# A change to a kernel

A Trainium2 kernel in raw Bass. Each change is traced through the code before it is run; then its result is given, and at the end why.

## The inputs

From the reference program:

~~~python
D_MODEL = 1024
BATCH = 1
SEQ = 1024
DEPTH = 1
CHUNK = 64
HEAD_DIM = 64
NORM_EPS = 1e-6
SB_HEADS = 4
SB_BLOCK = 128
SWA_HEADS = 4
SWA_KV_HEADS = 2
SWA_GROUP = SWA_HEADS // SWA_KV_HEADS
SWA_WINDOW = 128
SWA_WINDOW_CHUNKS = SWA_WINDOW // CHUNK
GLA_HEADS = 4
GLA_DK = 64
GLA_DV = 128
GLA_GATE_RANK = 16
GLA_GATE_TAU = 16.0
SB_W = SB_HEADS * HEAD_DIM
SWA_QW = SWA_HEADS * HEAD_DIM
SWA_KVW = SWA_KV_HEADS * HEAD_DIM
GLA_KW = GLA_HEADS * GLA_DK
GLA_VW = GLA_HEADS * GLA_DV
MIX_W = SB_W + SWA_QW + GLA_VW
IN_SPLITS = (SB_W, SB_W, SB_W, SWA_QW, SWA_KVW, SWA_KVW, GLA_KW, GLA_KW, GLA_VW, GLA_VW, GLA_GATE_RANK)
IN_W = sum(IN_SPLITS)
PEER_HEADS = 8
PEER_KEYS = 128
PEER_EXPERTS = PEER_KEYS * PEER_KEYS
PEER_DQ = 256
PEER_TOPK = 16
PEER_TOKEN_BLOCK = 128
kernel_name = "hybrid_sb_swa_gla_peer_trunk"
F32 = jnp.float32
_drawn_inputs = setup_inputs
def setup_inputs(seed: int = 0) -> dict:
    key = jax.random.key(seed)
    ks = jax.random.split(key, 20)
    n = jax.random.normal
    L, D = DEPTH, D_MODEL
    return {
        "x": n(ks[0], (BATCH, SEQ, D), F32),
        "c": n(ks[1], (BATCH, D), F32),
        "w_ada": n(ks[2], (L, D, 6 * D), F32) * (0.3 * D ** -0.5),
        "b_ada": n(ks[3], (L, 6 * D), F32) * 0.01,
        "g_norm_mix": 1.0 + 0.02 * n(ks[4], (L, D), F32),
        "w_in": n(ks[5], (L, D, IN_W), F32) * D ** -0.5,
        "g_q": 1.0 + 0.02 * n(ks[6], (L, HEAD_DIM), F32),
        "g_k": 1.0 + 0.02 * n(ks[7], (L, HEAD_DIM), F32),
        "sinks": 0.5 * n(ks[8], (L, SWA_HEADS), F32),
        "w_gla_a": n(ks[9], (L, GLA_GATE_RANK, GLA_KW), F32) * GLA_GATE_RANK ** -0.5,
        "b_gla_a": 0.01 * n(ks[10], (L, GLA_KW), F32),
        "g_mix_out": 1.0 + 0.02 * n(ks[11], (L, MIX_W), F32),
        "w_out": n(ks[12], (L, MIX_W, D), F32) * MIX_W ** -0.5,
        "g_norm_ffn": 1.0 + 0.02 * n(ks[13], (L, D), F32),
        "w_peer_q": n(ks[14], (L, D, PEER_HEADS * PEER_DQ), F32) * D ** -0.5,
        "peer_keys": n(ks[15], (L, 2, PEER_KEYS, PEER_DQ // 2), F32) * (PEER_DQ // 2) ** -0.5,
        "peer_u": n(ks[16], (L, PEER_EXPERTS, D), F32) * D ** -0.5,
        "peer_v": n(ks[17], (L, PEER_EXPERTS, D), F32),
    }
def setup_inputs(seed=0):
    import zlib
    import numpy as np
    out = dict(_drawn_inputs(seed))
    spreads = {}
    factors = {'b_ada': 3.414,
     'g_norm_mix': 6.988,
     'g_q': 8.0,
     'g_k': 8.0,
     'sinks': 8.0,
     'w_gla_a': 3.623,
     'b_gla_a': 64.0,
     'g_mix_out': 21.594,
     'g_norm_ffn': 26.198}
    for name, (base, spread) in spreads.items():
        noise = np.random.default_rng([zlib.crc32(name.encode()), seed]).standard_normal(out[name].shape)
        drawn = base * np.exp(spread * noise) if base else spread * noise
        out[name] = __import__('jax').numpy.asarray(drawn.astype(out[name].dtype))
    for name, factor in factors.items():
        out[name] = (out[name] * factor).astype(out[name].dtype)
    return out
~~~

## The kernel

This version passes the check below. Parts that the changes do not touch are left out, as marked.

~~~python
from contextlib import ExitStack
import numpy as np
import concourse.bass as bass
from concourse import mybir
F32 = mybir.dt.float32
F32R = mybir.dt.float32r
BF16 = mybir.dt.bfloat16
U32 = mybir.dt.uint32
ALU = mybir.AluOpType
ACT = mybir.ActivationFunctionType
AX = mybir.AxisListType
LINE = 512
P = 128
T = 1024
NT = T // P
D = 1024
KD = D // P
HALF = 512
EPS = 1e-6
HD = 64
H = 4
DV = 128
CHUNK = 64
NC = T // CHUNK
RANK = 16
TAU = 16.0
PH = 8
KEYS = 128
TOPK = 16
NEG = -1.0e30
SOFT_LINEAR = 30.0
NFM = 8
TMW = 256
NTM = 7
TM_SBV, TM_SWQ, TM_SWK, TM_SWV, TM_GV, TM_GG = 0, 256, 512, 640, 768, 1280
QKG = 6
SWA_ORDER = (0, 2, 1, 3)
NA = 4
NB_TILES = NT - NA
TA = NA * P
TBD = NB_TILES * P
PICKS = P * NA
class Steps:
    def __init__(self, eng, sem):
        self.eng, self.sem, self.n = eng, sem, 0
    def link(self, ins):
        self.n += 1
        ins.then_inc(self.sem, 1)
        self.eng.wait_ge(self.sem, self.n)
# ... lines 50 to 59 left out
def allocators(nc, ctx):
    def sb(name, shape, dt=F32):
        return ctx.enter_context(nc.sbuf_tensor(name, shape, dt, align_bytes=LINE if dt is F32R else 32))
    def ps(name, shape, dt=F32):
        return ctx.enter_context(nc.psum_tensor(name, shape, dt))
    def sem(name):
        TAKEN.append(nc.alloc_semaphore(name))
        return TAKEN[-1]
    return sb, ps, sem
class Norm:
    def __init__(self, nc, ctx, k, src, which, hi, lo, tag):
        sb, ps, sem = allocators(nc, ctx)
        self.nc, self.k, self.src, self.which, self.hi, self.lo = nc, k, src, which, hi, lo
        self.x = sb(tag + "x", [P, 4, D])
        self.square = sb(tag + "square", [P, D])
        self.ssq = sb(tag + "ssq", [P, NT])
        self.std = sb(tag + "std", [P, NT])
# ... lines 77 to 88 stand in the diff
        return parts[n // per][:, :, n % per * P:(n % per + 1) * P]
    def load(self, sp, n):
        if n >= 4:
            sp.wait_ge(self.normed, n - 3)
        sp.dma_start(self.x[:, n % 4], self.src[n * P:(n + 1) * P, :]).then_inc(self.x_in[n % 4], 16)
    def deviation(self, act, n):
# ... lines 95 to 97 left out
        self.nc.scalar.activation(self.square[:], self.x[:, n % 4], ACT.Square,
                                  accum_out=self.ssq[:, n:n + 1]).then_inc(self.ssq_ready, 1)
        act.wait_ge(self.ssq_ready, n + 1)
# ... lines 101 to 108 stand in the diff
        dve.wait_ge(self.std_ready, n + 1)
        dve.wait_ge(self.x_in[n % 4], 16 * (n // 4 + 1))
        self.nc.vector.reciprocal(self.rstd[:, n:n + 1], self.std[:, n:n + 1]).then_inc(self.rstd_ready, 1)
        dve.wait_ge(self.rstd_ready, n + 1)
        if n >= 2:
# ... lines 114 to 136 stand in the diff
        mm.then_inc(self.turned_ready, 1)
    def on_scalar(self, act):
        self.deviation(act, 0)
        self.deviation(act, 1)
        for n in range(NT):
# ... lines 142 to 158 stand in the diff
        HJ = KD // 2
        BUF = 4
        c_raw = sb("c_raw", [P, KD])
        c_sig = sb("c_sig", [P, KD])
        c_act = k.c_act
        c_rep = sb("c_rep", [P, KD, P])
        b_col, g_col = k.b_col, k.g_col
        w = sb("w_ada_half", [P, BUF, KD, HALF])
# ... lines 167 to 222 stand in the diff
                norm.prepare(dve)
                dve.wait_ge(c_in, 16)
# ... lines 225 to 232 stand in the diff
                    dve.wait_ge(row_ready, i + 1)
                    nc.vector.tensor_tensor(masked[:], row[:, i].rearrange("p (j c) -> p j c", j=HJ),
                                            k.ident[:].unsqueeze(1).to_broadcast([P, HJ, P]),
                                            ALU.mult).then_inc(row_taken, 1)
                    dve.wait_ge(row_taken, i + 1)
                    s.link(nc.vector.tensor_reduce(column[:], masked[:], AX.X, ALU.add))
                    if m == 0:
                        s.link(nc.vector.tensor_tensor(k.shift[:, 0, js], column[:], b_col[:, m, js], ALU.add))
                    else:
# ... lines 242 to 260 stand in the diff
        HJ = KD // 2
        BUFS = 4
        late = [(m, h) for m in (2, 5, 4, 3) for h in range(2)]
        LAST = len(late) * KD
        ada = [raw[:, b // 2, KD * P + b % 2 * HALF:KD * P + (b % 2 + 1) * HALF] for b in range(BUFS)]
        part = [wide_row[:, b * HALF:(b + 1) * HALF] for b in range(2)]
        decay = wide_row[:, 0:2 * NC].rearrange("p (g n) -> p g n", g=2)
        def spare(at):
            return tm[:, :, at:at + P]
# ... lines 270 to 275 stand in the diff
            return a.rearrange("p (t c) -> p t c", c=P)
        column = k.late_column
# ... lines 278 to 308 stand in the diff
                def load_late(i):
                    m, h = late[i]
                    for kk in range(KD):
                        n = KD * i + kk
                        if n >= BUFS:
                            sp.wait_ge(ada_used, n - BUFS + 1)
                        src = d["w_ada"][kk * P:(kk + 1) * P, m * D + h * HALF:m * D + (h + 1) * HALF]
                        sp.dma_start(ada[n % BUFS], src).then_inc(ada_in[n % BUFS], 16)
# ... lines 317 to 326 stand in the diff
                    if 1 <= n <= len(late):
                        load_late(n - 1)
            @block.scalar
            def _(act):
                def logs(g):
                    act.wait_ge(capped, g + 1)
                    s.link(nc.scalar.activation(soft[g], soft[g], ACT.Exp))
                    nc.scalar.activation(soft[g], soft[g], ACT.Ln, bias=1.0).then_inc(soft_ready, 1)
                def exponentials(g):
                    act.wait_ge(cum_ready, g + 1)
                    nc.scalar.activation(soft[g], cum[g], ACT.Exp, scale=1.0 / TAU).then_inc(e_ready, 1)
                    nc.scalar.activation(pre[g], cum[g], ACT.Exp, scale=-1.0 / TAU).then_inc(e_ready, 1)
                    ends = cum[g].rearrange("p t (n c) -> p t n c", c=CHUNK)[:, :, :, CHUNK - 1]
                    nc.scalar.activation(decay[:, g].rearrange("p (t n) -> p t n", t=NT), ends, ACT.Exp,
                                         scale=1.0 / TAU).then_inc(e_ready, 1)
                s = Steps(act, act_vec)
                load_exp_and_ln(nc)
                for n, (kind, j, wide) in enumerate(jobs):
# ... lines 345 to 352 stand in the diff
                        if n == LOG_AT:
                            logs(g)
                        if n == EXP_AT:
                            if g == 0:
# ... lines 357 to 362 stand in the diff
                def accumulate(i):
                    if i >= 2:
                        dve.wait_ge(row_ready, i - 1)
                    for kk in range(KD):
                        n = KD * i + kk
                        dve.wait_ge(ada_in[n % BUFS], 16 * (n // BUFS + 1))
# ... lines 369 to 371 left out
                        else:
                            dve.wait_ge(ada_used, n)
                            last = nc.vector.scalar_tensor_tensor(part[i % 2], ada[n % BUFS], c, part[i % 2],
                                                                  ALU.mult, ALU.add)
                        last.then_inc(ada_used, 1)
                def take(i):
                    m, h = late[i]
                    which, js, at = m // 3, slice(h * HJ, (h + 1) * HJ), slice(h * HALF, (h + 1) * HALF)
# ... lines 380 to 385 stand in the diff
                        nc.vector.tensor_tensor(k.shift[:, which, js], k.b_col[:, m, js], row[:, 0:HJ],
                                                ALU.subtract).then_inc(row_taken, 1)
                    else:
                        s.link(nc.vector.tensor_tensor(column[:], k.b_col[:, m, js], row[:, 0:HJ], ALU.subtract))
                        nc.vector.scalar_tensor_tensor(k.scale[:, which, js], column[:], 1.0, k.g_col[:, which, js],
                                                       ALU.add, ALU.mult).then_inc(row_taken, 1)
# ... lines 392 to 408 left out
                def scale_q_and_k(g):
                    dve.wait_ge(e_ready, 3 * g + 3)
                    q, key = tiles(fm[:, 4 + g]), tiles(fm[:, 6 + g])
                    nc.vector.scalar_tensor_tensor(q, q, float(HD) ** -0.5, soft[g], ALU.mult, ALU.mult).then_inc(q_scaled, 1)
                    nc.vector.tensor_tensor(key, key, pre[g], ALU.mult).then_inc(k_scaled, 1)
                for n, (kind, j, wide) in enumerate(jobs):
# ... lines 415 to 422 stand in the diff
                        take(n - 2)
                    if n < len(late):
# ... lines 425 to 430 left out
                        if n == SCALE_AT:
                            scale_q_and_k(g)
# ... lines 433 to 438 stand in the diff
                def late_rows(i):
                    m, h = late[i]
                    row = out[:, (i + 1) % 2, 3 * HALF:4 * HALF]
                    pe.wait_ge(ada_used, KD * (i + 1))
# ... lines 443 to 450 left out
                    mm.then_inc(row_ready, 1)
                def gate_rows(g):
                    if g == 0:
                        pe.wait_ge(gate_in, 48)
                        pe.wait_ge(evacuated, 1)
                    for h in range(2):
                        if g:
# ... lines 458 to 467 stand in the diff
                    if n >= 2:
                        pe.wait_ge(evacuated, n - 1)
                    wh = whi[:, n % 2, 0:KD * wide].rearrange("p (k c) -> p k c", k=KD)
                    wl = wlo[:, 0:KD * wide].rearrange("p (k c) -> p k c", k=KD)
                    if kind == "tm":
                        for t in range(NT):
                            at = slice(t * P, (t + 1) * P)
                            low_weights_last = [(hi, wh), (lo, wh)] * KD + [(hi, wl)] * KD
                            for i, (a, b) in enumerate(low_weights_last):
                                if t == 0 and i == 2 * KD:
                                    pe.wait_ge(lo_ready, n + 1)
# ... lines 479 to 484 stand in the diff
                            for i, (a, b) in enumerate([(wh, hi), (wh, lo)] * KD + [(wl, hi)] * KD):
                                if s == 0 and i == 2 * KD:
                                    pe.wait_ge(lo_ready, n + 1)
                                kk = i // 2 if i < 2 * KD else i - 2 * KD
                                mm = nc.tensor.matmul(out[0:wide, n % 2, at], a[:, kk], b[:, kk, at],
# ... lines 490 to 495 stand in the diff
    REST = slice(H * HD, D)
    SQRT_AT = NT + 1
# ... lines 498 to 503 left out
    with ExitStack() as ctx:
        sb, ps, sem = allocators(nc, ctx)
# ... lines 506 to 517 left out
        q_scaled, z_ready, capped, e_ready, l_ready, p_ready, run_ready, logw_ready, w_ready, pv_done, o_out, vec, \
            squared, summed, rooted, rstd_ready, head_summed, head_rooted, scaled, eps_ready = \
            map(sem, ("q_scaled", "z_ready", "capped", "e_ready", "l_ready", "p_ready", "run_ready", "logw_ready",
                      "w_ready", "pv_done", "o_out", "sb_vec", "sb_squared", "sb_summed", "sb_rooted", "sb_rstd_ready",
                      "sb_head_summed", "sb_head_rooted", "sb_scaled", "sb_eps_ready"))
        with nc.Block(no_gpsimd_drain=True) as block:
            @block.sync
            def _(sp):
                w_out.load(sp, 0, w_out.first[0])
                clear.part(sp, 1)
                clear.done(sp)
# ... lines 529 to 573 left out
            def _(dve):
# ... lines 575 to 592 left out
                def head_out(h):
                    src = out[:, h % 2].rearrange("p (t c) -> p t c", t=NT)
                    at = slice(h * HD, (h + 1) * HD)
                    dve.wait_ge(pv_done, NT * (h + 1))
                    nc.vector.tensor_copy(o[:, :, at], src).then_inc(o_out, 1)
# ... lines 598 to 637 left out
            def _(pool):
# ... lines 639 to 644 left out
                def scale(m, part):
# ... lines 646 to 716 left out
        sb, ps, sem = allocators(nc, ctx)
        bias = sb("sw_bias", [P, H, W2])
# ... lines 719 to 724 left out
        shifted = sb("sw_shifted", [P, 2, H])
# ... lines 726 to 730 left out
        raw = ps("sw_raw", [P, H, W2])
        turned = ps("sw_turned", [P, 2 * H, P])
# ... lines 733 to 745 left out
            def _(sp):
                sp.dma_start(bias[:], d["swa_bias"]).then_inc(sw_in, 16)
                sp.dma_start(sinks[:], d["sinks_rep"]).then_inc(sw_in, 16)
                sp.dma_start(k.mix_gain[:], d["g_mix_rep"]).then_inc(gain_in, 16)
            @block.gpsimd
            def _(pool):
                pool.wait_ge(gain_in, 16)
                pool.wait_ge(sig_ready, 1)
                for t in range(NT):
                    part = tm[:, t, TM_GG:TM_GG + H * DV]
                    nc.gpsimd.tensor_tensor(part, part, sig[:, t], ALU.mult).then_inc(silu_ready, 1)
                    pool.wait_ge(silu_ready, t + 1)
                    nc.gpsimd.tensor_tensor(part, part, k.mix_gain[:, D - H * DV:D], ALU.mult)
# ... lines 759 to 859 left out
        sb, ps, sem = allocators(nc, ctx)
# ... lines 861 to 886 left out
            def _(sp):
                for dst, name in ((near, "gla_near"), (gains, "qk_gain_rep")):
                    sp.dma_start(dst[:], d[name]).then_inc(gl_in, 16)
                clear.part(sp, 0)
# ... lines 891 to 1007 left out
def split_in_place(nc, ctx, name, shape, side="left"):
    start = -(-nc.sbuf_base // LINE) * LINE
    raw = ctx.enter_context(nc.sbuf_tensor(name, shape, F32, side=side, align_bytes=LINE))
# ... lines 1011 to 1013 left out
    PIECES = 8
    def __init__(self, nc, ctx, scratch):
        self.nc, self.scratch = nc, scratch
        sb, _, sem = allocators(nc, ctx)
        self.zeros = sb("clear_zeros", [P, TBD])
        self.zero_ready, self.cleared = sem("clear_zero_ready"), sem("clear_cleared")
# ... lines 1020 to 1024 left out
        for piece in range(which * self.PIECES, (which + 1) * self.PIECES):
# ... lines 1026 to 1030 left out
    def __init__(self, d, first, arrived):
        self.d, self.first, self.arrived = d, first, arrived
    def load(self, sp, half, dst):
        sp.dma_start(dst[:], self.d["w_out"][:, half * HALF:(half + 1) * HALF]
                     .rearrange("(k p) n -> p k n", p=P)).then_inc(self.arrived[half], 16)
def project_out_and_norm(nc, k, d, o, w_out, x1, his, los, load_ahead):
    with ExitStack() as ctx:
        sb, ps, sem = allocators(nc, ctx)
        SLOTS = 3
        PIECES = 4
        KQ = KD // PIECES
        hi = sb("po_hi", [P, 2, KD, P], F32R)
        lo = sb("po_lo", [P, 2, KD, P], F32R)
        second, second_low = split_in_place(nc, ctx, "po_w_second", [P, KD, HALF])
        raw, wlo = (w_out.first[0], second), (w_out.first[1], second_low)
        whi = sb("po_whi", [P, 2, KD, HALF], F32R)
# ... lines 1047 to 1049 left out
        turned = ps("po_turned", [P, 2, KD, P])
# ... lines 1051 to 1062 left out
        def columns(parts, t):
            return parts[t // NA][:, :, t % NA * P:(t % NA + 1) * P]
# ... lines 1065 to 1070 left out
            def _(sp):
                w_out.load(sp, 1, raw[1])
                for t in range(NT):
                    if t >= SLOTS:
                        sp.wait_ge(lo2_ready, t - SLOTS + 1)
                    sp.dma_start(slot(t), rows(d["x"], t)).then_inc(x_in[t % SLOTS], 16)
                load_ahead(sp)
# ... lines 1078 to 1082 left out
                def split_low(t):
                    pool.wait_ge(hi2_ready, t + 1)
                    nc.gpsimd.tensor_tensor(columns(los, t), blocks(t), columns(his, t).bitcast(F32),
                                            ALU.subtract).then_inc(lo2_ready, 1)
# ... lines 1087 to 1138 left out
                def split_low(t):
                    dve.wait_ge(hi_ready, t + 1)
                    if t >= 2:
                        dve.wait_ge(y_ready, ends[t - 2] + 1)
                    nc.vector.tensor_tensor(lo[:, t % 2], turned[:, t % 2], hi[:, t % 2].bitcast(F32),
                                            ALU.subtract).then_inc(lo_ready, 1)
# ... lines 1145 to 1152 left out
                def normalise(t):
                    dve.wait_ge(std_ready, t + 1)
                    nc.vector.reciprocal(rstd[:, t:t + 1], std[:, t:t + 1]).then_inc(rstd_ready, 1)
                    dve.wait_ge(rstd_ready, t + 1)
                    nc.vector.tensor_scalar(slot(t), o[:, t], rstd[:, t:t + 1], None, ALU.mult).then_inc(normed, 1)
                def modulate(t):
                    dve.wait_ge(turned2_ready, t + 1)
                    for j in range(KD):
                        last = nc.vector.tensor_scalar(blocks(t)[:, j], turned2[:, j], k.scale[:, 1, j:j + 1],
                                                       k.shift[:, 1, j:j + 1], ALU.mult, ALU.add)
                    last.then_inc(full_ready, 1)
# ... lines 1164 to 1185 left out
                def turn(t):
                    if t >= 2:
                        pe.wait_ge(lo_ready, t - 1)
                    for j in range(KD):
                        mm = nc.tensor.transpose(turned[:, t % 2, j], o[:, t, j * P:(j + 1) * P], k.ident[:])
                    mm.then_inc(turned_ready, 1)
# ... lines 1192 to 1220 left out
PER_HEAD = 12
# ... lines 1222 to 1224 left out
        sb, ps, sem = allocators(nc, ctx)
        self.nc, self.src, self.hi, self.lo, self.acts = nc, d["peer_u"], hi, lo, acts
# ... lines 1227 to 1233 left out
    def load(self, sp, n, c):
        src = self.src[n] if isinstance(n, int) else self.src[bass.ds(n, 1)].rearrange("a p k i -> (a p) k i")
        sp.dma_start(self.u[:, c], src).then_inc(self.u_in[c], 16)
# ... lines 1237 to 1244 left out
        dst = self.acts[n] if isinstance(n, int) else self.acts[bass.ds(n, 1)].rearrange("a i t -> (a i) t")
# ... lines 1246 to 1254 left out
    def split_low(self, dve, n, c, first):
        dve.wait_ge(self.uhi_ready, n + 1)
        if not first:
            dve.wait_ge(self.dots_ready, n - 1)
        for kk in (slice(0, KD // 2), slice(KD // 2, KD)):
            last = self.nc.vector.scalar_tensor_tensor(self.ulo[:, c, kk], self.uhi[:, c, kk].bitcast(F32), -1.0,
                                                       self.u[:, c, kk], ALU.mult, ALU.add)
        last.then_inc(self.ulo_ready, 1)
# ... lines 1263 to 1266 left out
        for kk in range(KD):
# ... lines 1268 to 1271 left out
        for kk in range(KD):
# ... lines 1273 to 1280 left out
class ExpertInputs:
    def __init__(self, nc, ctx, d):
        sem = allocators(nc, ctx)[2]
        def sb(name, shape, dt=F32):
            return ctx.enter_context(nc.sbuf_tensor(name, shape, dt, side="right", align_bytes=LINE if dt is F32R else 32))
# ... lines 1286 to 1294 left out
        src = self.d["peer_u"][n] if isinstance(n, int) else \
# ... lines 1296 to 1298 left out
        src = self.d["peer_v"][n] if isinstance(n, int) else \
# ... lines 1300 to 1306 left out
        for kk in (slice(0, KD // 2), slice(KD // 2, KD)):
# ... lines 1308 to 1314 left out
    def __init__(self, nc, ctx, d):
        sb, ps, sem = allocators(nc, ctx)
        self.d = d
        self.raw, self.keys, self.iota = sb("ro_raw", [P, 2, KD, P]), sb("ro_keys", [P, 2, KEYS]), sb("ro_iota", [P, TOPK])
        self.w_in, self.const_in = nc.alloc_semaphore("ro_w_in"), nc.alloc_semaphore("ro_const_in")
    def load(self, sp):
        sp.dma_start(self.raw[:], self.d["w_peer_q"][0]).then_inc(self.w_in, 16)
        sp.dma_start(self.keys[:], self.d["peer_keys_T"]).then_inc(self.const_in, 16)
        sp.dma_start(self.iota[:], self.d["iota_rep"][:, 0:TOPK]).then_inc(self.const_in, 16)
# ... lines 1324 to 1331 left out
        sb, ps, sem = allocators(nc, ctx)
# ... lines 1333 to 1337 left out
        before = sb("ro_before", [P, NB_TILES, TOPK])
        dense_place = sb("ro_dense_place", [P, P, NB_TILES], U32)
        raw, keys, iota, w_in, const_in = inputs.raw, inputs.keys, inputs.iota, inputs.w_in, inputs.const_in
        whi = sb("ro_whi", [P, 2, KD, P], F32R)
        wlo = sb("ro_wlo", [P, 2, KD, P], F32R)
# ... lines 1343 to 1358 left out
        shifted = sb("ro_shifted", [P, NT, TOPK])
# ... lines 1360 to 1613 left out
                def link(ins):
                    links[0] += 1
                    ins.then_inc(vec, 1)
                    dve.wait_ge(vec, links[0])
                    dve.nop(nofuse=True)
# ... lines 1619 to 1643 left out
def experts(nc, k, d, hi, lo, total, scratch, acts, sparse, x1, result, stream):
# ... lines 1645 to 1647 left out
    HELD = NY // 4
# ... lines 1649 to 1651 left out
    with ExitStack() as ctx:
        sb, ps, sem = allocators(nc, ctx)
# ... lines 1654 to 1657 left out
        whi = sb("ex_whi", [P, 2, 2, TBD], F32R)
        wlo = sb("ex_wlo", [P, 2, 2, TBD], F32R)
# ... lines 1660 to 1679 left out
        which = sparse.row[:].rearrange("p q t -> p (q t)")
# ... lines 1681 to 1688 left out
        with nc.Block(no_gpsimd_drain=True) as block:
# ... lines 1690 to 1787 left out
            def _(act):
# ... lines 1789 to 1791 left out
                def multiply(s, b, j, first):
                    i, h = j // 2, j % 2
                    act.wait_ge(row_in[i], 16 * s + 16)
                    act.wait_ge(pick_weighted, s + 1)
                    if not first or j >= 2:
                        act.wait_ge(row_added, 2 * PER * s + j - 1)
                    nc.scalar.activation(prod[:, h], ring[:, i, h * HALF:(h + 1) * HALF], ACT.Copy,
                                         scale=present[:, b, i:i + 1]).then_inc(prod_ready, 1)
# ... lines 1800 to 1828 left out
            def _(dve):
# ... lines 1830 to 1834 left out
                def add(s, n, first):
                    dst = total[:, NA + (HELD + n) // 2, n % 2 * HALF:(n % 2 + 1) * HALF]
# ... lines 1837 to 1857 left out
                def add_row(s, j, first):
# ... lines 1859 to 1863 left out
                    else:
                        dve.wait_ge(row_added, 2 * PER * s + j - 2 * NA + 1)
                        nc.vector.tensor_tensor(total[:, t, at], total[:, t, at], prod[:, h], ALU.add).then_inc(row_added, 1)
# ... lines 1867 to 1905 left out
                def finish(t):
# ... lines 1907 to 1916 left out
                    nc.vector.tensor_tensor(total[:, t], total[:, t], ring[:, t], ALU.add).then_inc(result_ready, 1)
# ... lines 1918 to 1930 left out
class Sparse:
    def __init__(self, nc, ctx):
        def sb(name, shape, dt=F32):
            return ctx.enter_context(nc.sbuf_tensor(name, shape, dt, side="right"))
        self.token = sb("sp_token", [P, NA])
        self.row = sb("sp_row", [P, P, NA], U32)
        self.place = sb("sp_place", [P, P, NA], U32)
        self.gate = sb("sp_gate", [P, P, NA])
def trunk(nc, d, out):
# ... lines 1940 to 1942 left out
    acts = nc.dram_tensor("act_scratch", [KEYS, P, TA], F32)
    with ExitStack() as ctx:
        sb, ps, sem = allocators(nc, ctx)
        k = Kept()
        k.ident = sb("ident", [P, P])
        k.shift, k.scale = sb("shift", [P, 2, KD]), sb("scale", [P, 2, KD])
        k.gate2 = sb("gate2", [P, D])
        with ExitStack() as mix:
            def sbm(name, shape, dt=F32):
                return mix.enter_context(nc.sbuf_tensor(name, shape, dt, side="right"))
# ... lines 1953 to 1956 left out
            with ExitStack() as parts:
                sbp = allocators(nc, parts)[0]
                k.neg_tri, k.neg_ones, k.sb_far, k.sb_near = (sbp(n, [P, P]) for n in names[1:])
                constants = tuple(zip((k.ident, k.neg_tri, k.neg_ones, k.sb_far, k.sb_near), names))
# ... lines 1961 to 1971 stand in the diff
                k.mix_gain = sbp("mix_gain", [P, D])
                w_out = OutWeights(d, split_in_place(nc, mix, "w_out_first", [P, KD, HALF], "right"), [sem(f"w_out_arrived{s}") for s in range(2)])
                sliding_window(nc, k, d, tm, o)
                stick_breaking(nc, k, d, fm, tm, o, w_out, clear)
# ... lines 1976 to 1990 left out
def _layout(inputs):
# ... lines 1992 to 1997 left out
    w_in = x["w_in"][0]
# ... lines 1999 to 2010 left out
    bias = np.where(((chunk_gap == 0) | (chunk_gap == 1))[:, None, :], -slopes[None, :, None] * dist[:, None, :], NEG)
# ... lines 2012 to 2049 left out
~~~

## The check

Each version is built for the chip and then run in the instruction-level simulator with its race detector on. The run must end, and the outputs must be finite and agree with the reference within bounds. A version can fail by a data race, a semaphore race, a deadlock, NaN or inf, wrong values, a read of memory that it has not written, or a refusal by the build. The simulator fills memory that was never written with NaN and refuses most reads of bytes that still belong to an earlier tile.

## Change 1, to the kernel above

~~~diff
--- before.py
+++ after.py
@@ -77,12 +77,11 @@
         self.rstd = sb(tag + "rstd", [P, NT])
         self.eps = sb(tag + "eps", [P, 1])
         self.xn = sb(tag + "xn", [P, 2, D])
-        self.full = sb(tag + "full", [P, 2, KD, P])
         self.turned = ps(tag + "turned", [P, 2, KD, P])
         self.x_in = [sem(tag + f"x_in{b}") for b in range(4)]
-        (self.ssq_ready, self.std_ready, self.rstd_ready, self.normed, self.turned_ready, self.full_ready,
+        (self.ssq_ready, self.std_ready, self.rstd_ready, self.normed, self.turned_ready,
          self.hi_ready, self.lo_ready, self.eps_ready) = map(
-            sem, [tag + n for n in ("ssq_ready", "std_ready", "rstd_ready", "normed", "turned_ready", "full_ready",
+            sem, [tag + n for n in ("ssq_ready", "std_ready", "rstd_ready", "normed", "turned_ready",
                                     "hi_ready", "lo_ready", "eps_ready")])
     def columns(self, parts, n):
         per = NT // len(parts)
@@ -101,8 +100,8 @@
         self.nc.scalar.activation(self.std[:, n:n + 1], self.ssq[:, n:n + 1], ACT.Sqrt, bias=self.eps[:, 0:1],
                                   scale=1.0 / D).then_inc(self.std_ready, 1)
     def split_high(self, act, n):
-        act.wait_ge(self.full_ready, n + 1)
-        self.nc.scalar.activation(self.columns(self.hi, n), self.full[:, n % 2], ACT.Copy).then_inc(self.hi_ready, 1)
+        act.wait_ge(self.turned_ready, n + 1)
+        self.nc.scalar.activation(self.columns(self.hi, n), self.turned[:, n % 2], ACT.Copy).then_inc(self.hi_ready, 1)
     def prepare(self, dve):
         self.nc.vector.memset(self.eps[:], EPS).then_inc(self.eps_ready, 1)
     def normalise(self, dve, n):
@@ -114,23 +113,14 @@
             dve.wait_ge(self.turned_ready, n - 1)
         self.nc.vector.tensor_scalar(self.xn[:, n % 2], self.x[:, n % 4], self.rstd[:, n:n + 1], None,
                                      ALU.mult).then_inc(self.normed, 1)
-    def modulate(self, dve, n):
-        dve.wait_ge(self.turned_ready, n + 1)
-        if n >= 2:
-            dve.wait_ge(self.lo_ready, n - 1)
-        for j in range(KD):
-            last = self.nc.vector.tensor_scalar(self.full[:, n % 2, j], self.turned[:, n % 2, j],
-                                                self.k.scale[:, self.which, j:j + 1],
-                                                self.k.shift[:, self.which, j:j + 1], ALU.mult, ALU.add)
-        last.then_inc(self.full_ready, 1)
-    def split_low(self, pool, n):
-        pool.wait_ge(self.hi_ready, n + 1)
-        self.nc.gpsimd.tensor_tensor(self.columns(self.lo, n), self.full[:, n % 2],
+    def split_low(self, dve, n):
+        dve.wait_ge(self.hi_ready, n + 1)
+        self.nc.vector.tensor_tensor(self.columns(self.lo, n), self.turned[:, n % 2],
                                      self.columns(self.hi, n).bitcast(F32), ALU.subtract).then_inc(self.lo_ready, 1)
     def turn(self, pe, n):
         pe.wait_ge(self.normed, n + 1)
         if n >= 2:
-            pe.wait_ge(self.full_ready, n - 1)
+            pe.wait_ge(self.lo_ready, n - 1)
         for j in range(KD):
             mm = self.nc.tensor.transpose(self.turned[:, n % 2, j], self.xn[:, n % 2, j * P:(j + 1) * P],
                                           self.k.ident[:])
@@ -142,17 +132,16 @@
             if n + 2 < NT:
                 self.deviation(act, n + 2)
             self.split_high(act, n)
-    def on_vector(self, dve):
-        self.normalise(dve, 0)
-        self.normalise(dve, 1)
-        for n in range(NT):
-            self.modulate(dve, n)
-            if n + 2 < NT:
-                self.normalise(dve, n + 2)
-    def on_gpsimd(self, pool):
-        for n in range(NT):
-            self.split_low(pool, n)
-def adaln_and_norm(nc, k, d, constants, hi, lo):
+class InWeights:
+    def __init__(self, nc, ctx, d, raw):
+        sem = allocators(nc, ctx)[2]
+        self.d, self.raw, self.arrived = d, raw, [sem("w_in_arrived0"), sem("w_in_arrived1")]
+        self.jobs = [("lr", 0, RANK)] + [("fm", j, P) for j in range(NFM)] + [("tm", j, TMW) for j in range(NTM)]
+    def load(self, sp, n):
+        kind, j, wide = self.jobs[n]
+        src = self.d["w_in_lr"] if kind == "lr" else self.d["w_in_fm" if kind == "fm" else "w_in_tm"][j]
+        sp.dma_start(self.raw[:, n % 2, 0:KD * wide], src).then_inc(self.arrived[n % 2], 16)
+def adaln_and_norm(nc, k, d, constants, hi, lo, w_in):
     with ExitStack() as ctx:
         sb, ps, sem = allocators(nc, ctx)
         norm = Norm(nc, ctx, k, d["x"], 0, (hi,), (lo,), "n1_")
@@ -167,56 +156,59 @@
         masked = sb("ada_masked", [P, HJ, P])
         column = sb("ada_column", [P, HJ])
         row = ps("mod_row", [P, BUF, HALF])
-        w_in = [sem(f"ada_w_in{b}") for b in range(BUF)]
+        ada_in = [sem(f"ada_w_in{b}") for b in range(BUF)]
         const_in, c_in, small_in, c_sig_ready, c_ready, row_ready, row_taken, vec = map(sem, (
             "const_in", "ada_c_in", "ada_small_in", "c_sig_ready", "c_ready", "mod_row_ready", "mod_row_taken",
             "ada_vec"))
         halves = [(m, h) for m in (1, 0) for h in range(2)]
+        PIECES = [[(0, KD)]] * 3 + [[(0, HJ), (HJ, KD)]]
         with nc.Block() as block:
             @block.sync
             def _(sp):
                 def load_half(i):
                     m, h = halves[i]
                     src = d["w_ada"][:, m * D + h * HALF:m * D + (h + 1) * HALF].rearrange("(k p) n -> p k n", p=P)
-                    sp.dma_start(w[:, i % BUF], src).then_inc(w_in[i % BUF], 16)
+                    for x, y in PIECES[i]:
+                        sp.dma_start(w[:, i, x:y], src[:, x:y]).then_inc(ada_in[i], 16)
                 sp.dma_start(c_raw[:], d["c_col"]).then_inc(c_in, 16)
-                load_half(0)
+                norm.load(sp, 0)
                 for dst, name in constants:
                     sp.dma_start(dst[:], d[name]).then_inc(const_in, 16)
                 for dst, name in ((b_col, "b_ada_col"), (g_col, "g_norm_col")):
                     sp.dma_start(dst[:], d[name]).then_inc(small_in, 16)
-                for which, dst in enumerate((k.gate1, k.gate2)):
-                    sp.dma_start(dst[:], d["b_gate_rep"][:, which]).then_inc(small_in, 16)
+                for n in range(1, 4):
+                    norm.load(sp, n)
+                load_half(0)
+                for n in range(4, NT):
+                    norm.load(sp, n)
                 load_half(1)
                 load_half(2)
-                norm.load(sp, 0)
+                w_in.load(sp, 0)
+                w_in.load(sp, 1)
                 load_half(3)
-                for n in range(1, NT):
-                    norm.load(sp, n)
             @block.scalar
             def _(act):
                 act.wait_ge(c_in, 16)
                 nc.scalar.activation(c_sig[:], c_raw[:], ACT.Sigmoid).then_inc(c_sig_ready, 1)
                 norm.on_scalar(act)
-            @block.gpsimd
-            def _(pool):
-                norm.on_gpsimd(pool)
             @block.tensor
             def _(pe):
                 def multiply(i):
-                    pe.wait_ge(w_in[i], 16)
-                    for kk in range(KD):
-                        mm = nc.tensor.matmul(row[:, i], c_rep[:, kk], w[:, i, kk],
-                                              start=kk == 0, stop=kk == KD - 1)
+                    for piece, (x, y) in enumerate(PIECES[i]):
+                        pe.wait_ge(ada_in[i], 16 * (piece + 1))
+                        for kk in range(x, y):
+                            mm = nc.tensor.matmul(row[:, i], c_rep[:, kk], w[:, i, kk],
+                                                  start=kk == 0, stop=kk == KD - 1)
                     mm.then_inc(row_ready, 1)
+                pe.wait_ge(const_in, 16 * len(constants))
+                for n in range(NT - 3):
+                    norm.turn(pe, n)
                 pe.wait_ge(c_ready, 1)
-                for i in range(4):
+                multiply(0)
+                for n in range(NT - 3, NT):
+                    norm.turn(pe, n)
+                for i in range(1, 4):
                     multiply(i)
-                pe.wait_ge(const_in, 16 * len(constants))
-                norm.turn(pe, 0)
-                for n in range(NT):
-                    if n + 1 < NT:
-                        norm.turn(pe, n + 1)
             @block.vector
             def _(dve):
                 s = Steps(dve, vec)
@@ -225,8 +217,6 @@
                 dve.wait_ge(c_sig_ready, 1)
                 s.link(nc.vector.tensor_tensor(c_act[:], c_raw[:], c_sig[:], ALU.mult))
                 nc.vector.tensor_copy(c_rep[:], c_act[:].unsqueeze(2).to_broadcast([P, KD, P])).then_inc(c_ready, 1)
-                dve.wait_ge(small_in, 64)
-                dve.wait_ge(const_in, 16 * len(constants))
                 def take(i):
                     m, h = halves[i]
                     js = slice(h * HJ, (h + 1) * HJ)
@@ -242,19 +232,21 @@
                         s.link(nc.vector.tensor_tensor(column[:], column[:], b_col[:, m, js], ALU.add))
                         s.link(nc.vector.scalar_tensor_tensor(k.scale[:, 0, js], column[:], 1.0,
                                                               g_col[:, 0, js], ALU.add, ALU.mult))
-                for i in range(3):
-                    take(i)
                 norm.normalise(dve, 0)
                 norm.normalise(dve, 1)
-                take(3)
                 for n in range(NT):
-                    norm.modulate(dve, n)
+                    norm.split_low(dve, n)
                     if n + 2 < NT:
                         norm.normalise(dve, n + 2)
-def project_in(nc, k, d, hi, lo, fm, tm, wide_row):
+                dve.wait_ge(small_in, 32)
+                dve.wait_ge(const_in, 16 * len(constants))
+                for i in range(4):
+                    take(i)
+def project_in(nc, k, d, hi, lo, fm, tm, wide_row, w_in):
     with ExitStack() as ctx:
         sb, ps, sem = allocators(nc, ctx)
-        raw = sb("w_in_raw", [P, 2, KD * TMW])
+        raw, jobs, w_arrived = w_in.raw, w_in.jobs, w_in.arrived
+        bias = sb("w_in_bias", [P, 1])
         whi = sb("w_in_hi", [P, 2, KD * TMW], F32R)
         wlo = sb("w_in_lo", [P, KD * TMW], F32R)
         out = ps("w_in_out", [P, 2, 2048])
@@ -270,6 +262,11 @@
         pre, soft, cum = ([spare(at), spare(at + P)] for at in (TM_GV, TM_GV + 2 * P, TM_GG))
         fresh, lr = spare(TM_GG + 2 * P)[:, 0], spare(TM_GG + 3 * P)[0:RANK]
         wa, ba = tm[0:RANK, 0, TM_SBV:TM_SBV + 2 * P], tm[:, 1, TM_SBV:TM_SBV + 2]
+        bias_row = wide_row[:, TMW:2 * TMW]
+        def shifted(n):
+            if jobs[n][0] == "tm":
+                return wide_row[:, (2 + n % 2) * TMW:(3 + n % 2) * TMW]
+            return tm[:, 0, TM_SWQ + n % 2 * P:TM_SWQ + n % 2 * P + jobs[n][2]]
         ADD_AT, LOG_AT, SCAN_AT, EXP_AT, SCALE_AT = 3, 5, 9, 10, 11
         assert SCALE_AT <= NFM + 1 + TM_GV // TMW
         def tiles(a):
@@ -278,31 +275,36 @@
         ada_in = [sem(f"late_w_in{b}") for b in range(BUFS)]
         ada_used, row_ready, row_taken, vec, act_vec = map(sem, (
             "late_w_used", "late_row_ready", "late_row_taken", "late_vec", "gl_act_vec"))
-        w_arrived = [sem("w_in_arrived0"), sem("w_in_arrived1")]
+        gates_in, shifted_ready, bias_ready, bias_taken, pool_vec = map(sem, (
+            "gate_bias_in", "w_in_shifted_ready", "w_in_bias_ready", "w_in_bias_taken", "w_in_pool_vec"))
         hi_ready, lo_ready, done, evacuated, gate_in, pre_ready, pre_taken, capped, soft_ready, cum_ready, e_ready, \
             q_scaled, k_scaled = map(
                 sem, ("w_in_hi_ready", "w_in_lo_ready", "w_in_done", "w_in_evacuated", "gl_gate_in", "gl_pre_ready",
                       "gl_pre_taken", "gl_capped", "gl_soft_ready", "gl_cum_ready", "gl_e_ready", "gl_q_scaled",
                       "gl_k_scaled"))
-        jobs = [("lr", 0, RANK)] + [("fm", j, P) for j in range(NFM)] + [("tm", j, TMW) for j in range(NTM)]
-        def source(kind, j):
-            if kind == "lr":
-                return d["w_in_lr"]
-            return d["w_in_fm" if kind == "fm" else "w_in_tm"][j]
         def evacuate(eng, n, who):
             kind, j, wide = jobs[n]
             if (kind == "tm") != bool(who):
                 return
+            if kind != "tm":
+                eng.wait_ge(bias_ready, n + 1)
+                nc.scalar.activation(bias[0:wide], out[0:wide, (n + 1) % 2, 0:1], ACT.Copy,
+                                     scale=-1.0).then_inc(bias_taken, 1)
             eng.wait_ge(done, n + 1)
+            eng.wait_ge(bias_taken, n + 1)
             if kind == "fm":
-                nc.scalar.activation(fm[:, j], out[:, n % 2, 0:T], ACT.Copy).then_inc(evacuated, 1)
+                nc.scalar.activation(fm[:, j], out[:, n % 2, 0:T], ACT.Identity,
+                                     bias=bias[:, 0:1]).then_inc(evacuated, 1)
             elif kind == "lr":
-                nc.scalar.activation(lr, tiles(out[0:RANK, n % 2, 0:T]), ACT.Copy).then_inc(evacuated, 1)
+                nc.scalar.activation(lr, tiles(out[0:RANK, n % 2, 0:T]), ACT.Identity,
+                                     bias=bias[0:RANK, 0:1]).then_inc(evacuated, 1)
             else:
                 if j == 0:
                     eng.wait_ge(evacuated, n)
-                nc.vector.tensor_copy(tm[:, :, j * TMW:(j + 1) * TMW],
-                                      out[:, n % 2].rearrange("p (t c) -> p t c", t=NT)).then_inc(evacuated, 1)
+                nc.vector.tensor_tensor(tm[:, :, j * TMW:(j + 1) * TMW],
+                                        out[:, n % 2].rearrange("p (t c) -> p t c", t=NT),
+                                        bias_row.unsqueeze(1).to_broadcast([P, NT, TMW]),
+                                        ALU.subtract).then_inc(evacuated, 1)
         with nc.Block(no_gpsimd_drain=True) as block:
             @block.sync
             def _(sp):
@@ -317,10 +319,13 @@
                 for n, (kind, j, wide) in enumerate(jobs):
                     if n >= 2:
                         sp.wait_ge(lo_ready, n - 1)
-                    if kind == "tm":
-                        sp.wait_ge(ada_used, LAST)
-                    sp.dma_start(raw[:, n % 2, 0:KD * wide], source(kind, j)).then_inc(w_arrived[n % 2], 16)
+                        sp.wait_ge(shifted_ready, n - 1)
+                        if kind == "tm":
+                            sp.wait_ge(ada_used, LAST)
+                        w_in.load(sp, n)
                     if n == 1:
+                        for which, dst in enumerate((k.gate1, k.gate2)):
+                            sp.dma_start(dst[:], d["b_gate_rep"][:, which]).then_inc(gates_in, 16)
                         for dst, name in ((wa, "w_gla_a"), (ba, "b_gla_col"), (fresh, "chunk_fresh")):
                             src = d[name][:, 0:P] if dst is fresh else d[name]
                             sp.dma_start(dst, src).then_inc(gate_in, 16)
@@ -345,8 +350,11 @@
                     act.wait_ge(w_arrived[n % 2], 16 * (n // 2 + 1))
                     if n >= 2:
                         act.wait_ge(done, n - 1)
-                    nc.scalar.activation(whi[:, n % 2, 0:KD * wide], raw[:, n % 2, 0:KD * wide],
-                                         ACT.Copy).then_inc(hi_ready, 1)
+                    for kk in range(KD):
+                        at = slice(kk * wide, (kk + 1) * wide)
+                        last = nc.scalar.activation(whi[:, n % 2, at], raw[:, n % 2, at], ACT.Copy,
+                                                    scale=k.scale[:, 0, kk:kk + 1])
+                    last.then_inc(hi_ready, 1)
                     if n >= 1:
                         evacuate(act, n - 1, 0)
                     for g in range(2):
@@ -357,6 +365,24 @@
                                 act.wait_ge(row_ready, len(late))
                             exponentials(g)
                 evacuate(act, len(jobs) - 1, 0)
+            @block.gpsimd
+            def _(pool):
+                s = Steps(pool, pool_vec)
+                for n, (kind, j, wide) in enumerate(jobs):
+                    pool.wait_ge(w_arrived[n % 2], 16 * (n // 2 + 1))
+                    if n >= 2:
+                        pool.wait_ge(bias_ready, n - 1)
+                    if kind == "tm" and j == 0:
+                        pool.wait_ge(row_ready, len(late))
+                    for kk in range(KD):
+                        w, by = raw[:, n % 2, kk * wide:(kk + 1) * wide], k.shift[:, 0, kk:kk + 1]
+                        if kk == 0:
+                            last = nc.gpsimd.tensor_scalar(shifted(n), w, by, None, ALU.mult)
+                        else:
+                            last = nc.gpsimd.scalar_tensor_tensor(shifted(n), w, by, shifted(n), ALU.mult, ALU.add)
+                        if kk < KD - 1:
+                            s.link(last)
+                    last.then_inc(shifted_ready, 1)
             @block.vector
             def _(dve):
                 s = Steps(dve, vec)
@@ -380,6 +406,8 @@
                     row = out[:, (i + 1) % 2, 3 * HALF:4 * HALF]
                     dve.wait_ge(row_ready, i + 1)
                     if m in (2, 5):
+                        if i == 0:
+                            dve.wait_ge(gates_in, 32)
                         gate = (k.gate1, k.gate2)[which][:, at]
                         nc.vector.tensor_tensor(gate, gate, row, ALU.subtract).then_inc(row_taken, 1)
                     elif m == 3:
@@ -415,8 +443,11 @@
                     dve.wait_ge(hi_ready, n + 1)
                     if n >= 1:
                         dve.wait_ge(done, n)
-                    nc.vector.tensor_tensor(wlo[:, 0:KD * wide], raw[:, n % 2, 0:KD * wide],
-                                            whi[:, n % 2, 0:KD * wide].bitcast(F32), ALU.subtract).then_inc(lo_ready, 1)
+                    for kk in range(KD):
+                        at = slice(kk * wide, (kk + 1) * wide)
+                        last = nc.vector.scalar_tensor_tensor(wlo[:, at], raw[:, n % 2, at], k.scale[:, 0, kk:kk + 1],
+                                                              whi[:, n % 2, at].bitcast(F32), ALU.mult, ALU.subtract)
+                    last.then_inc(lo_ready, 1)
                     if n >= 1:
                         evacuate(dve, n - 1, 1)
                     if 2 <= n < len(late) + 2:
@@ -433,6 +464,11 @@
                     if n == SCALE_AT:
                         dve.wait_ge(q_scaled, 2)
                         dve.wait_ge(k_scaled, 2)
+                    if kind == "tm":
+                        dve.wait_ge(bias_ready, n + 1)
+                        if j:
+                            dve.wait_ge(evacuated, n)
+                        nc.vector.tensor_copy(bias_row, out[:, (n + 1) % 2, 0:TMW]).then_inc(bias_taken, 1)
                 evacuate(dve, len(jobs) - 1, 1)
             @block.tensor
             def _(pe):
@@ -458,10 +494,22 @@
                             pe.wait_ge(pre_taken, h + 1)
                         nc.tensor.matmul(out[:, h, 2 * HALF:3 * HALF], wa[:, g * P:(g + 1) * P], lr[:, h * NA:(h + 1) * NA],
                                          start=True, stop=True).then_inc(pre_ready, 1)
+                def shift_product(n):
+                    pe.wait_ge(shifted_ready, n + 1)
+                    if n:
+                        pe.wait_ge(evacuated, n)
+                    if jobs[n][0] == "tm":
+                        nc.tensor.matmul(out[:, (n + 1) % 2, 0:TMW], k.neg_ones[:], shifted(n),
+                                         start=True, stop=True).then_inc(bias_ready, 1)
+                    else:
+                        nc.tensor.matmul(out[0:jobs[n][2], (n + 1) % 2, 0:1], shifted(n), k.neg_ones[:, 0:1],
+                                         start=True, stop=True).then_inc(bias_ready, 1)
                 for n, (kind, j, wide) in enumerate(jobs):
                     if n in (ADD_AT, ADD_AT + 1):
                         gate_rows(n - ADD_AT)
                     pe.wait_ge(hi_ready, n + 1)
+                    if n:
+                        pe.wait_ge(bias_taken, n)
                     if kind == "tm":
                         pe.wait_ge(row_taken, min(n - 2, len(late)))
                         pe.wait_ge(pre_taken, 4)
@@ -479,6 +527,8 @@
                                 kk = i // 2 if i < 2 * KD else i - 2 * KD
                                 mm = nc.tensor.matmul(out[:, n % 2, t * TMW:(t + 1) * TMW], a[:, kk, at], b[:, kk],
                                                       start=i == 0, stop=i == 3 * KD - 1)
+                            if t == NT // 2:
+                                shift_product(n)
                     else:
                         for s in range(2):
                             at = slice(s * HALF, (s + 1) * HALF)
@@ -490,6 +540,8 @@
                                                       start=i == 0, stop=i == 3 * KD - 1)
                             if s == 0 and 1 <= n <= len(late):
                                 late_rows(n - 1)
+                            if s == 0:
+                                shift_product(n)
                     mm.then_inc(done, 1)
 def stick_breaking(nc, k, d, fm, tm, o, w_out, clear):
     units = [(h, j) for h in range(H) for j in range(NT - 1, -1, -1)]
@@ -1961,11 +2013,13 @@
                 with ExitStack() as normed:
                     hi, lo = (normed.enter_context(nc.sbuf_tensor(n, [P, KD, T], F32R, side="right", align_bytes=LINE))
                               for n in ("h_hi", "h_lo"))
-                    adaln_and_norm(nc, k, d, constants, hi, lo)
+                    w_in = InWeights(nc, normed, d, normed.enter_context(
+                        nc.sbuf_tensor("w_in_raw", [P, 2, KD * TMW], F32, side="right")))
+                    adaln_and_norm(nc, k, d, constants, hi, lo, w_in)
                     fm = sbp("fm", [P, NFM, T])
                     tm = sbp("tm", [P, NT, NTM * TMW])
                     wide_row = sbp("wide_row", [P, T])
-                    project_in(nc, k, d, hi, lo, fm, tm, wide_row)
+                    project_in(nc, k, d, hi, lo, fm, tm, wide_row, w_in)
                 o = sbm("mix_out", [P, NT, D])
                 clear = Clear(nc, parts, gates)
                 gated_linear(nc, k, d, fm, tm, wide_row, o, clear)
~~~

### Trace

1. Hunks in order.
- Norm: `full` and `full_ready` go; `split_high` and `split_low` read PSUM `turned`, and `split_low` moves to Vector.
- `InWeights`: holds `raw`, `arrived[2]`, `jobs`, `load`.
- `adaln_and_norm`: `w_in` sems become `ada_in[4]`; new `PIECES`; SP, PE and Vector orders change; the GpSimd block goes; `small_in` total becomes 32.
- `project_in`: `bias`, `bias_row`, `shifted(n)`; sems `gates_in, shifted_ready, bias_ready, bias_taken, pool_vec`; evacuation adds a bias; scaled weight splits per `kk`; GpSimd sums shift × weight; PE `shift_product`.
- trunk: `w_in_raw` is right-side, allocated before `adaln_and_norm`.

2. Norm PSUM. `turned` takes 2·8·128·4 = 8 KiB, 4 banks; `mod_row` takes the other 4. Is a turned bank overwritten early? `turn(n)` waits `lo_ready, n - 1`, so for n=2 it waits 1, split_low(0). split_low(0) waits `hi_ready, 1`, so the Scalar read precedes the Vector read. Only one input of the subtract is in PSUM. Moving it off GpSimd was required, since the Trainium skill's PSUM page bars GpSimd from PSUM. Closed.

3. adaLN progress. SP: c_raw, x0, constants, small, x1..x3, half 0, x4..x7, halves 1 and 2, w_in 0 and 1, half 3. Load 4 waits `normed` 1 and load 7 waits 4. PE does turns 0..4 after `const_in`, with no need of `c_ready`; Vector does normalise 0,1, then split_low(n), normalise(n+2). normalise(3) follows split_low(1), which needs turn(1). Nothing needs half 0 before x4. After turn 4, PE takes multiply(0), then turns 5..7, whose x loads do not depend on it. Vector's `take(0)` comes after all splits, and `multiply(1..3)` need no take. No cycle.

4. `PIECES[3] = [(0, 4), (4, 8)]`. `load_half(3)` issues two DMAs back to back, each `.then_inc(ada_in[3], 16)`, with no wait between. PE runs, for piece 0, `pe.wait_ge(ada_in[3], 16)` and then reads `w[:, 3, 0..3]`; for piece 1 it waits 32. Can 16 be reached without piece 0 landed? Both DMAs have P=128 outermost, so each spreads over 16 engines that add 1 apiece. Ten engines of the first and six of the second also give 16. The DMA page of the Trainium skill states this case: with two DMAs in flight on one semaphore, a wait for 16·(k+1) can pass before DMA k has landed, and completion is not FIFO per issuing engine.

5. Does anything else order piece 0 before PE reads it? PE's preceding waits are on `ada_in[0]`, `ada_in[1]`, `ada_in[2]`, `normed`, `lo_ready`, `const_in` and `c_ready`; none comes after piece 0. SP does no wait between the two. The 16 wait is therefore one that increments of either DMA can meet, and the reads of `w[:, 3, 0:4]` hang on it. Halves 0..2 have one DMA each and are sound. `const_in` and `small_in` are waited at their full totals. `x_in[n % 4]` never has two loads in flight: load n waits for the normalise that consumed n-4. The suspicion stands.

6. `w_in.arrived` across blocks. Jobs 0 and 1 use different sems. Job 2 adds to arrived[0] after `lo_ready, 1` and `shifted_ready, 1`; Vector's low split follows hi_ready, so both the Scalar and GpSimd waits for 16 have passed. Sound. Whether the unseen TAKEN handling clears anything between blocks is in left-out lines.

7. Raw overlap. Jobs 0..8 use columns 0:1024; the late slots use 1024:2048. tm loads wait `ada_used` 64. Closed.

8. `shifted(n)`. For n<9 it is `tm[:, 0, 256..512]`, away from `wa` (0:256) and the spares (768 up). For tm, n=9 uses wide_row 768:1024 and n=10 uses 512:768. Those are `part[1]`; GpSimd waits `row_ready` 8 first. Reuse waits `bias_ready, n - 1`, job n-2's product. Each accumulation step is linked. `bias_row` is 256:512 in `part[0]`; Vector writes it after `bias_ready` 10, later than late_rows(7) on PE. `decay` is 0:32. Closed.

9. Product and bias. Job n's product writes bank 0 of half (n+1)%2 after `evacuated, n`. Job n itself uses half n%2; late rows use bank 3 and gate rows bank 2. Job n+1 waits `bias_taken, n+1` before overwriting that bank. At n=0 the writes are `out[0:16, 1, 0:1]`, and Scalar reads them after `bias_ready` 1. Rewriting `bias` at n+1 follows bias_ready n+2, hence evacuated n+1. Incrementers of `bias_taken` change from Scalar (job 8) to Vector (job 9), ordered by evacuated 9 before product 9. Signs: the product is −b; Scalar negates and adds; Vector subtracts. Both give +b.

10. Deadlock trips. n=5: Scalar evacuates job 4 before `logs`, so PE product(5) can pass. n=9: Scalar evacuates 8, PE product(9) runs, Vector copies bias_row after its scans. n=10: Vector evacuates 9 before waiting bias_ready 11. n=15: the same pattern, then the final evacuate. No cycle.

11. Gates: two DMAs, `gates_in` waited at 32 before take(0), the first gate use. `late` updates only index 1 of shift and scale, so GpSimd and Scalar reads of index 0 are safe.

12. Space in `project_in`, printed tiles: left 512+128+4096+2048+32768+57344+4096 = 100992, +32 bias, aligned to 101376, +16384+8192 = 125952; right 65536+16384 = 81920; sum 207872. Before: 100992+16384 = 117376, aligned to 117760, +24576 = 142336, +65536 = 207872. The bias fits in the old padding, so the sum is unchanged. The adaLN phase holds about 190 KiB. Closed.

13. Operands: `ACT.Copy` with a [P,1] scale is an existing form; Identity with a bias is ordinary. The Trainium skill does not say whether GpSimd takes scalar_tensor_tensor; a small remaining risk.

14. Ranking. The one fault found is step 4: `pe.wait_ge(ada_in[3], 16)` with two DMAs adding to `ada_in[3]`. It is met in the first block and exists by structure, whatever the simulated timing. It would be reported as an ambiguous semaphore wait before the data overlap is. The remaining doubt is whether the detector treats two DMAs of one queue as ordered; the stated completion rule says they are not. The forecast is a semaphore race.

Verdict before the run: it fails with a semaphore race (chance of passing: 30 in 100).

### Result

The version was refused by the build.

~~~text
ValueError: I-779: Engine Pool is invalid for TensorScalarPtr instruction. Must be DVE. A scalar_tensor_tensor runs only on the Vector engine (DVE), and the compiler refuses the program. Use nc.vector.scalar_tensor_tensor
  line 2101, in kernel: trunk(nc, d, out)
  line 2022, in trunk: project_in(nc, k, d, hi, lo, fm, tm, wide_row, w_in)
  line 368, in project_in: @block.gpsimd
  line 382, in _: last = nc.gpsimd.scalar_tensor_tensor(shifted(n), w, by, shifted(n), ALU.mult, ALU.add)
~~~

## Trying a fix

The build stops at I-779: engine Pool may not run `scalar_tensor_tensor`. The quoted source line is the `else` branch of the new `@block.gpsimd` loop in `project_in`, reached at `kk == 1` of job 0; the `tensor_scalar` at `kk == 0` had passed. Step 13 had only called this a small risk. The printed Vector uses of that operation are legal.

To keep the sum on Pool, the repair has to supply multiply-and-add as two Pool operations, with room for the product. A new tile of 1 KiB is risky because left-out tiles also take space. For jobs 0 to 8, `tm[:, 1, 256:384]` is unused; for "tm" jobs, `wide_row[:, 128:256]` is free after `row_ready` 8. So 256 columns go in two halves. The product is reused across jobs, so Pool also waits for its own `shifted_ready`.

~~~diff
--- before.py
+++ after.py
@@ -378,10 +378,15 @@
                         w, by = raw[:, n % 2, kk * wide:(kk + 1) * wide], k.shift[:, 0, kk:kk + 1]
                         if kk == 0:
-                            last = nc.gpsimd.tensor_scalar(shifted(n), w, by, None, ALU.mult)
-                        else:
-                            last = nc.gpsimd.scalar_tensor_tensor(shifted(n), w, by, shifted(n), ALU.mult, ALU.add)
-                        if kk < KD - 1:
-                            s.link(last)
+                            s.link(nc.gpsimd.tensor_scalar(shifted(n), w, by, None, ALU.mult))
+                            continue
+                        product = wide_row[:, P:2 * P] if kind == "tm" else tm[:, 1, TM_SWQ:TM_SWQ + wide]
+                        for c in range(0, wide, P):
+                            at = slice(c, min(c + P, wide))
+                            s.link(nc.gpsimd.tensor_scalar(product, w[:, at], by, None, ALU.mult))
+                            last = nc.gpsimd.tensor_tensor(shifted(n)[:, at], shifted(n)[:, at], product, ALU.add)
+                            if kk < KD - 1 or c + P < wide:
+                                s.link(last)
                     last.then_inc(shifted_ready, 1)
+                    pool.wait_ge(shifted_ready, n + 1)
             @block.vector
             def _(dve):
~~~

Only `tensor_scalar` and `tensor_tensor` remain on Pool, and every product write and read is linked, so I-779 should go. No space is added. The new risks are a left-out use of the borrowed columns, and rounding of the separate product, which is small. The larger doubt is the fault that step 4 found and the refusal hid: two DMAs share `ada_in[3]` and PE waits for 16. That keeps the chance low. Chance of passing: 32 in 100.

The patched version failed with a semaphore race.

~~~text
SemaphoreRace: PE (I-242) waits for semaphore $117 ada_w_in3 >= 16, which can be met by SP (I-77) (incremented it to 16) and also by SP (I-78) (incremented it to 32): on hardware the wait may pass after either.
~~~

### A second try, on top of the first

The first fault is gone: the build ended and Pool's I-779 did not return. What shows now is the fault that the refusal hid, and that step 4 found. PE's `pe.wait_ge(ada_in[i], 16 * (piece + 1))` at `i = 3`, `piece = 0` is the message's wait for `ada_w_in3` >= 16. SP's I-77 and I-78 are the two DMAs of `PIECES[3]`, issued with no wait between; the simulator counted 16 and 32, but increments of either can fill the first 16.

The two-piece split needs one semaphore per piece. Waiting for 32 at once would undo it, and a wait on SP would only hold the second DMA back. A fifth semaphore, indexed `i + piece`, keeps it. Halves 0 to 2 have one piece each; no other printed wait stops at part of such a count.

~~~diff
--- before.py
+++ after.py
@@ -157,5 +157,5 @@
         column = sb("ada_column", [P, HJ])
         row = ps("mod_row", [P, BUF, HALF])
-        ada_in = [sem(f"ada_w_in{b}") for b in range(BUF)]
+        ada_in = [sem(f"ada_w_in{b}") for b in range(BUF + 1)]
         const_in, c_in, small_in, c_sig_ready, c_ready, row_ready, row_taken, vec = map(sem, (
             "const_in", "ada_c_in", "ada_small_in", "c_sig_ready", "c_ready", "mod_row_ready", "mod_row_taken",
@@ -169,6 +169,6 @@
                     m, h = halves[i]
                     src = d["w_ada"][:, m * D + h * HALF:m * D + (h + 1) * HALF].rearrange("(k p) n -> p k n", p=P)
-                    for x, y in PIECES[i]:
-                        sp.dma_start(w[:, i, x:y], src[:, x:y]).then_inc(ada_in[i], 16)
+                    for piece, (x, y) in enumerate(PIECES[i]):
+                        sp.dma_start(w[:, i, x:y], src[:, x:y]).then_inc(ada_in[i + piece], 16)
                 sp.dma_start(c_raw[:], d["c_col"]).then_inc(c_in, 16)
                 norm.load(sp, 0)
@@ -196,5 +196,5 @@
                 def multiply(i):
                     for piece, (x, y) in enumerate(PIECES[i]):
-                        pe.wait_ge(ada_in[i], 16 * (piece + 1))
+                        pe.wait_ge(ada_in[i + piece], 16)
                         for kk in range(x, y):
                             mm = nc.tensor.matmul(row[:, i], c_rep[:, kk], w[:, i, kk],
~~~

Each of the five semaphores now gets exactly one DMA, and PE waits for its full 16 before it reads that piece, so the ambiguity is gone. The cost is one more semaphore in the first block. The run stopped in that block, so `project_in` with its new Pool sums, bias products and borrowed columns has still not been run through; a race or a left-out use there is the remaining risk. It is more likely to pass than not. Chance of passing: 70 in 100.

The patched version passed the check.

The pass confirms that the two repairs together satisfy the check; it was not run on a chip. The patch cures both faults and keeps the split into pieces and the sum on Pool. The fused step is given up for a multiply and an add. The final `pool.wait_ge` was not tested alone, and the borrowed columns rest partly on left-out lines. "every product write and read is linked" is false: a job's last add is not linked, and the wait on `shifted_ready` covers it.

## Why change 1 failed

The deciding rule comes from the build's message: the fused form belongs to the Vector engine alone. No schedule takes part. Before the change, `project_in` had no GpSimd block.

The second rule is the one that step 4 takes from the DMA page: a count tells which transfer landed only if no other transfer in flight can fill it. Earlier, each half of `w_ada` loaded in `adaln_and_norm` was one DMA with its own semaphore.

On a chip. The build refuses this version, so no program exists and nothing reaches a chip.

The trace in hindsight. Step 13 went wrong. It reached the deciding call and left it as "a small remaining risk", with no ground for calling it small. Every `scalar_tensor_tensor` in the printed part of the passing kernel is on `nc.vector`, while its printed GpSimd arithmetic is `tensor_tensor`. The added call was thus the first printed one of its kind on that engine, and its legality is tested before any semaphore.

Steps 4 and 5 hold: they found the second fault, which the first try's run reported as a semaphore race. Step 14 called it "the one fault found" and made it the forecast, but a refusal by the build precedes any race, so the version failed in another way first.

To carry over. When a change puts an instruction on GpSimd, check that this instruction form is accepted on that engine before weighing any race, since the build refuses it first. A fused `scalar_tensor_tensor` seen only on `nc.vector` is not shown to be legal on `nc.gpsimd`, even where `tensor_scalar` and `tensor_tensor` are. A refusal can also hide a race, so mend both: give each DMA in flight its own semaphore where a wait has to tell them apart.
